# A change to a kernel

A Trainium2 kernel in raw Bass. Each change is traced through the code before it is run; then its result is given, and at the end why.

## The inputs

From the reference program:

~~~python
D_MODEL = 2048
BATCH = 1
SEQ = 256
DEPTH = 1
HEAD_DIM = 128
ATTN_WIDTH = 3 * D_MODEL // 4
N_ATTN_HEADS = ATTN_WIDTH // HEAD_DIM
ATTN_GROUPS = ((128, 1), (512, 4), (2048, 16))
N_GROUPS = len(ATTN_GROUPS)
HEADS_PER_GROUP = N_ATTN_HEADS // N_GROUPS
ATTN_OUT_WIDTH = HEADS_PER_GROUP * HEAD_DIM
BAND = 128
ROPE_THETA = 10000.0
POOL_WIDTH = D_MODEL // 4
POOL_WINDOWS = (2, 4, 8, 16)
POOL_GROUP = POOL_WIDTH // len(POOL_WINDOWS)
IN_WIDTH = 3 * ATTN_WIDTH + POOL_WIDTH + 2 * D_MODEL
PEER_HEADS = 8
PEER_QUERY_DIM = 256
PEER_HALF = PEER_QUERY_DIM // 2
PEER_N_KEYS = 128
PEER_N_EXPERTS = PEER_N_KEYS * PEER_N_KEYS
PEER_TOPK = 16
PEER_CHUNK = 128
EPS = 1e-6
CTX_LEN = 256
GRID_W = 64
DA_HEADS = 8
DA_HALF = HEAD_DIM // 2
MLA_HEADS = 8
MLA_NOPE = 128
MLA_ROPE = 64
MLA_V = 128
Q_RANK = 384
KV_RANK = 256
ROPE_DIM = 64
ROPE_BASE = 10000.0
D_FF = 5632
CONV_W = 3
N_MOD = 6
Q_BLOCK = 128
DA_WIDTH = DA_HEADS * HEAD_DIM
MLA_WIDTH = MLA_HEADS * MLA_V
def setup_inputs(seed=0):
    out = dict(first_inputs(seed))
    for name, value in second_inputs(seed + 1).items():
        if name != "x":
            out[name + "_2"] = value
    return out
def setup_inputs(seed=0):
    import zlib
    import numpy as np
    out = dict(_drawn_inputs(seed))
    spreads = {}
    factors = {'ada_b': 3.513,
     'norm1_g': 8.0,
     'pool_scale': 3.372,
     'norm2_g': 6.858,
     'final_g': 2.877,
     'norm1_w_2': 7.817,
     'q_norm_w_2': 8.0,
     'kv_norm_w_2': 8.0,
     'w_uq_2': 3.122,
     'lambda_q1_2': 4.538,
     'lambda_q2_2': 8.0,
     'lambda_k2_2': 8.0,
     'subln_w_2': 17.28,
     'norm2_w_2': 3.768,
     'conv_b_2': 8.0}
    for name, (base, spread) in spreads.items():
        noise = np.random.default_rng([zlib.crc32(name.encode()), seed]).standard_normal(out[name].shape)
        drawn = base * np.exp(spread * noise) if base else spread * noise
        out[name] = jnp.asarray(drawn.astype(out[name].dtype))
    for name, factor in factors.items():
        out[name] = (out[name] * factor).astype(out[name].dtype)
    return out
~~~

## The kernel

This version passes the check below. Parts that the changes do not touch are left out, as marked.

~~~python
from contextlib import ExitStack
import numpy as np
import concourse.bass as bass
from concourse import mybir
ALU = mybir.AluOpType
ACT = mybir.ActivationFunctionType
AX = mybir.AxisListType.X
F32 = mybir.dt.float32
F32R = mybir.dt.float32r
U32 = mybir.dt.uint32
BF16 = mybir.dt.bfloat16
P = 128
T = 256
D = 2048
# ... lines 15 to 19 left out
SLOTS = 4
# ... lines 21 to 34 left out
CTX = 256
TA = CTX + T
H2 = 8
# ... lines 38 to 41 left out
RING = 4
BANKS = 4
U = 8
PIECES = 4
APART = 64 / 1024
DEEP = 2 * PIECES
# ... lines 48 to 50 left out
ROW_SLOT = [r % 4 for r in range(16)] + [r % 2 for r in range(32)] + [(4, 5, 0, 1)[r % 4] for r in range(16)]
# ... lines 52 to 64 left out
PB = 4
OHT, OHB = 4, 4
TWO = 2
TILES = {}
_t = 0
for _name, _n in (("qk", 24), ("v", 12), ("gate", 36), ("branch", 8), ("wo", 16), ("wq", 16),
                  ("ahead", 16), ("first", 16), ("peer", 224), ("in2", 30), ("uq", 4), ("ukv", 2), ("wo2", 16), ("up", 88), ("down", 64)):
    TILES[_name] = _t
    _t += _n
OUTS = {}
_t = 0
for _name, _n in (("qk", 24), ("v", 12), ("gate", 40), ("branch", 32), ("wo", 16), ("wq", 16),
                  ("ahead", 16), ("first", 16), ("peer", 224), ("q2", 8), ("c2", 6), ("k2", 8), ("v2", 8), ("uq", 16), ("ukv", 16),
                  ("wo2", 16), ("up", 88), ("down", 16), ("end", 0)):
    OUTS[_name] = _t
    _t += _n
MIX_AFTER = 35
SPLIT, USED = {}, {}
# ... lines 83 to 89 stand in the diff
    _t += _tiles * _pieces
    _n += _tiles * _pieces - _outs
CONST = {}
_t = 0
for _name, _n in (("mask0", 3 * P), ("mask1", 3 * T), ("cos1", T), ("sin1", T), ("perm1", P),
# ... lines 95 to 120 left out
def before(name, what):
    ahead = NORMS[:NORM_AT[name]]
    if what == "squares":
        return sum(max(1, n[1] // 4) for n in ahead)
    if what == "scaled":
        return sum(n[1] for n in ahead)
    return sum(n[1] for n in ahead if n[4])
class Chain:
    def __init__(self, eng, sem):
        self.eng, self.sem, self.n, self.turn = eng, sem, 0, None
# ... lines 131 to 149 left out
def build_program(nc, A, out):
    with ExitStack() as ctx:
        def sb(name, shape, dt=F32):
            return ctx.enter_context(nc.sbuf_tensor(name, shape, dt))
        def sem(name):
            return ctx.enter_context(nc.semaphore(name))
# ... lines 156 to 158 left out
        ring = sb("ring", [P, RING, D])
# ... lines 160 to 176 left out
        ring_low = nc.alloc_sbuf_tensor_at("ring_low", [P, RING, D], F32R, offset=nc.lookup_mloc("ring").addr)[:]
        def split_room(name, kb, *shape):
            return nc.alloc_sbuf_tensor_at(name, [P, *shape], F32R, offset=arena_at + int(kb * 1024))[:]
        ps = ctx.enter_context(nc.psum_tensor("ps", [P, 8, 512], F32))
        gates_dram = nc.dram_tensor("gates_scratch", (NG, P, NBLK, 16 * BLK), F32, kind="Internal").ap()
        def room(kb, *shape, dt=F32):
            n = int(np.prod(shape))
            at = int(kb * 256)
# ... lines 185 to 253 left out
        WP = split_room("w_parts", 80 + APART, DEEP, PB * P)
# ... lines 255 to 259 left out
        X2 = nc.alloc_sbuf_tensor_at("x2", [P, KC, TA], F32, offset=arena_at + 81 * 1024)[:]
        X2L, X2H = split_room("x2_low", 81, KC, TA), split_room("x2_high", 49, KC, TA)
        W2 = split_room("w_parts_2", 113 + APART, DEEP, PB * P)
        q2 = room(0, H2, T)
        k2 = room(8, H2, TA)
        v2 = room(24, 4, H2 * P)
# ... lines 266 to 271 stand in the diff
        sq_q = spare2[:, 2 * TA:2 * TA + 3 * T].rearrange("p (a b) -> p a b", a=3)
        rope2 = [spare2[:, 2 * T * j:2 * T * (j + 1)].rearrange("p (a b) -> p a b", a=2) for j in range(2)]
        kn = room(72, H2, TA)
        qm = room(88, 2 * H2, T)
        mix = cb[:, :, :].rearrange("p a (b c) -> p (a b) c", c=T)
# ... lines 277 to 279 left out
        sq8 = room(16, H2, T)
        diag = room(24, 2 * H2, P)
        head_rms = rs[:, 0:2 * H2]
        ML, MH = split_room("heads_low", 16.5, KC, T), split_room("heads_high", 32.5, KC, T)
# ... lines 284 to 297 left out
        def in2_tile(n):
            for name, many in (("q2", 8), ("c2", 6), ("k2", 8), ("v2", 8)):
# ... lines 300 to 302 left out
        def at_free(stage_name, i, per, u, j):
            if stage_name == "down":
                n, p = u // 4, 3 * (u % 4) + j
                if p == 6:
                    return None, i * (per // 4) + (OUTS["down"] + n)
                return i * (11 * per // 4) + (3 + USED["down"] + 11 * n + (p - 6 if p >= 7 else p - 5)), None
            if stage_name == "branch":
                return None, OUTS["branch"] + PIECES * u + j + 1 - BRANCH_DEEP
# ... lines 311 to 316 stand in the diff
        a_slot = [sem(f"a_slot{j}") for j in range(6)]
        a_free = sem("a_free")
        x_in = sem("x_in")
        c_in = sem("c_in")
        const_in = sem("const_in")
# ... lines 322 to 339 left out
        scaled = sem("scaled")
# ... lines 341 to 389 left out
        sub_sum = sem("sub_sum")
        sub_var = sem("sub_var")
        sub_std = sem("sub_std")
        sub_diag = sem("sub_diag")
        sub_wide = sem("sub_wide")
# ... lines 395 to 400 stand in the diff
        out_done = sem("out_done")
        hi_ready = sem("hi_ready")
        lo_ready = sem("lo_ready")
        piece_used = sem("piece_used")
        xh_ready = sem("xh_ready")
# ... lines 406 to 409 left out
        def _(sp):
            def load(slot, src, made, n=D):
                if made is not None:
                    sp.wait_ge(acc_full, made)
                sp.dma_start(ring[:, slot % RING, 0:n], src).then_inc(w_slot[slot % RING], 16)
# ... lines 415 to 441 left out
            for t in range(8):
                load(t, A["w_branch"][t], 72 - RING + t + 1 if t < RING else OUTS["branch"] + 4 * (t - RING + 1))
                if t == RING - 1:
                    sp.wait_ge(acc_full, OUTS["branch"])
# ... lines 446 to 455 left out
            first = OUTS["peer"] + 1 - RING
# ... lines 457 to 460 left out
            first = OUTS["q2"] + 1 - RING
# ... lines 462 to 474 left out
            first = OUTS["up"] + 1 - RING
# ... lines 476 to 480 left out
            with sp.Fori(0, KC - 1) as i:
                for u in range(RING):
                    if u < 3:
                        sp.wait_ge(piece_used, i * 11 + (PIECES - 1 + USED["down"] + 3 * u + 3))
# ... lines 485 to 490 left out
        def _(pool_e):
            def ada_load(tile, slot, src):
                pool_e.wait_ge(a_free, tile + 1)
                pool_e.dma_start(ada[:, slot, :], src).then_inc(a_slot[slot], 16)
# ... lines 495 to 501 left out
            pool_e.wait_ge(acc_full, OUTS["branch"])
            for r in range(EARLY_ROWS, 64):
                if r == EARLY_ROWS + 2:
                    pool_e.wait_ge(acc_full, OUTS["wo"])
                row_load(r)
            pool_e.wait_ge(acc_full, OUTS["wq"])
# ... lines 508 to 521 left out
            def turn_loads(i, last=False):
                for u in range(LAST_DUAL + LAST_SINGLE if last else PER_TURN):
                    if last and u == 6:
                        pool_e.wait_ge(acc_full, OUTS["peer"] + 32 * (TURNS - 1) + 16)
# ... lines 526 to 534 left out
        def _(act):
            ch = Chain(act, act_done)
            def act_fn(*a, **k):
                return nc.scalar.activation(*a, **k)
            def norm(name, src, sqd, dst, shift=None, cols=T, high_to=None, also_high=None):
# ... lines 540 to 544 left out
                act_fn(rs[:, 0:cols], rs[:, 0:cols], ACT.Sqrt).then_inc(std_ready, 1)
# ... lines 546 to 576 left out
            def high(parts, stage_name, i, per, u, slot, n=PIECES * PB, pieces=PIECES, fresh=False, only=None):
                for j in range(pieces) if only is None else (only,):
                    w = min(PB, n - PB * j) * P
                    used, full = at_free(stage_name, i, per, u, j)
# ... lines 581 to 589 left out
            def tile_in(name, i, per, u):
                act.wait_ge(w_slot[u % RING], i * (16 * per // RING) + 16 * ((TILES[name] + u) // RING + 1))
# ... lines 592 to 641 left out
            for k in range(36):
# ... lines 643 to 649 left out
                else:
# ... lines 651 to 656 left out
                    to = ga[:, k - 4, :] if k < 20 else gb[:, k - 20, :]
# ... lines 658 to 724 left out
            for n in range(16):
# ... lines 726 to 729 left out
                act.wait_ge(acc_full, o + 1)
                act_fn(pq[:, n, :], ps[:, o % BANKS, 0:T], ACT.Copy).then_inc(acc_free, 1)
# ... lines 732 to 734 left out
            def hold(n):
                o = OUTS["ahead"] + n
                act.wait_ge(acc_full, o + 1)
                act_fn(held[:, n, :], ps[:, o % BANKS, 0:T], ACT.Gelu).then_inc(acc_free, 1)
            def spread(tb):
                act.wait_ge(topf_ready, tb + 1)
                for j in range(2):
                    act_fn(ids_wide[j], topf.rearrange("p (h s) k -> p h s k", s=2)[:, :, j, :].unsqueeze(3)
                           .broadcast_to([P, EH, TOPK, TOPK]), ACT.Copy).then_inc(ids_spread, 1)
            def soft(tb):
                act.wait_ge(cand_ready, tb + 1)
                act_fn(ids[:, 2, :].rearrange("p (h k) -> p h k", h=EH), cv, ACT.Exp).then_inc(gate_exp, 1)
            def turned(tb):
                act.wait_ge(ids_turned, tb + 1)
                act_fn(idT[:, :, tb * P:(tb + 1) * P], ps[:, 4, 0:3 * P].rearrange("p (a b) -> p a b", a=3),
                       ACT.Copy).then_inc(ids_copied, 1)
# ... lines 751 to 763 left out
            def gate_step(i, n):
                act.wait_ge(oh_dve, i * (2 * OHB) + (n + 1))
                for q in range(OHT):
                    tok = i * (2 * OHB * OHT) + (OHT * n + q)
                    ins = act_fn(oh2[n % OHB][:, q, :], oh2[n % OHB][:, q, :], ACT.Copy, scale=idT[:, 2, tok:tok + 1])
                ins.then_inc(oh_gated, 1)
            def block_turn(i, last=False):
                for j in range(2):
# ... lines 772 to 774 left out
                    for q in range(OHB):
# ... lines 776 to 779 left out
                        act_fn(stage[j][:, :, OHT * q:OHT * q + OHT],
                               ps[:, 4 + q, :].rearrange("p (t c) -> p c t", t=OHT), ACT.Copy).then_inc(g_copied, 1)
# ... lines 782 to 785 left out
                            tile_in("first", 0, 0, u)
# ... lines 787 to 791 left out
            def high_of_first(b):
                act.wait_ge(held_gated, (4, 5, 6, 8)[b])
                act_fn(FH[:, 4 * b:4 * b + 4, :], held[:, 4 * b:4 * b + 4, :], ACT.Copy).then_inc(first_high, 1)
# ... lines 795 to 801 left out
                    tile_in("first", 0, 0, u + 1)
# ... lines 803 to 810 left out
            def gelu(i, u):
                act.wait_ge(acc_full, i * 32 + (OUTS["peer"] + u + 1))
# ... lines 813 to 844 left out
            root("a2", scale=1.0 / D)
            act_fn(rs[:, T:2 * T], rs[:, T:2 * T], ACT.Sqrt).then_inc(root_first, 1)
            shift_high_pairs("a2", sq_h, X2[:, :, CTX:], X2H[:, :, CTX:], coef_f, mod2[:, 0:KC])
            def out_copy(o, to, n=T):
                act.wait_ge(acc_full, o + 1)
                src = ps[:, o % BANKS, 0:n]
                if len(to.shape) == 3:
                    src = src.rearrange("p (a b) -> p a b", a=to.shape[1])
                return act_fn(to, src, ACT.Copy)
# ... lines 854 to 859 stand in the diff
                if n + 1 < 30:
                    name, u = in2_tile(n + 1)
                    tile_in("in2", 0, 0, n + 1)
                    high(W2, name, 0, 0, u, (n + 1) % RING)
                if n == 2:
                    root("ctx")
# ... lines 866 to 871 stand in the diff
                    root_of("q", T)
                name, u = in2_tile(n - 1)
                bank_at = (OUTS[name] + u) % BANKS
                if name == "q2":
                    out_copy(OUTS[name] + u, q2[:, u, :]).then_inc(acc_free, 1)
                elif name == "k2":
                    out_copy(OUTS[name] + u, k2[:, u, :], TA).then_inc(acc_free, 1)
                elif name == "c2":
                    to = ckv[:, u, :] if u < 2 else kr if u == 2 else cq[:, u - 3, :]
                    out_copy(OUTS[name] + u, to, TA if u < 3 else T).then_inc(acc_free, 1)
                elif u % 2:
                    act.wait_ge(acc_full, OUTS[name] + u + 1)
                    act_fn(v2[:, :, (u // 2) * T:(u // 2 + 1) * T],
                           ps[:, bank_at - 1:bank_at + 1, :].rearrange("p a (b c) -> p (a b) c", c=T), ACT.Copy)\
                        .then_inc(acc_free, 2)
                if n == 15:
# ... lines 888 to 898 stand in the diff
                two = u < 16
                act.wait_ge(max_ready, 8 + 1 + u + 1)
                for j in range(2 if two else 1):
                    c = 4 * (u % 3) + j
                    ins = act_fn(prob[u % 3][:, j, :], ps[:, 2 * (u % 3) + j, :], ACT.Exp,
# ... lines 904 to 906 left out
            def stage_turn(u):
# ... lines 908 to 910 left out
                act_fn(wt2[u % 2], ps[:, 6, :], ACT.Copy).then_inc(pt_copied, 1)
            def stage_out(u):
                head, qb = u // 2, u % 2
                act.wait_ge(o_ready, 8 + u + 1)
                cols, src = slice(qb * P, (qb + 1) * P), ps[:, 7, (u % 2) * P:(u % 2 + 1) * P]
                if u >= 16:
                    act_fn(mix[:, head, cols], src, ACT.Copy).then_inc(mix_raw, 1)
                    act_fn(MH[:, head, cols], src, ACT.Copy).then_inc(o_copied, 1)
                else:
                    act_fn(mix[:, head, cols], src, ACT.Copy).then_inc(o_copied, 1)
            stage_exp(0)
            for s in range(32 + 1):
# ... lines 923 to 935 left out
                if s in (28, 29):
                    four = slice(4 * (s - 28), 4 * (s - 28) + 4)
                    act.wait_ge(mixed, 2 * (s - 27))
                    act_fn(MH[:, four, :], mix[:, four, :], ACT.Copy).then_inc(mix_high, 1)
# ... lines 940 to 942 left out
                        tile_in("wo2", 0, 0, u)
                    high(WO2, "wo2", 0, 0, u, u, only=j)
            for n in range(2, KC + 3):
                if n < 16:
                    tile_in("wo2", 0, 0, n)
# ... lines 948 to 953 left out
                if n >= 3:
                    c = n - 3
                    act.wait_ge(acc_free, BANKS + OUTS["wo2"] + c + 1)
# ... lines 957 to 959 left out
            def gate_row(i, p):
                act.wait_ge(acc_full, i * U + (OUTS["up"] + 2 * p + 1))
# ... lines 962 to 979 left out
            def down_high(i, u):
                act.wait_ge(w_slot[u % RING], i * (16 * 16 // RING) + 16 * ((TILES["down"] + u) // RING + 1))
# ... lines 982 to 1001 left out
        def _(pe):
            mm = nc.tensor.matmul
            ones, ident = cst("ones"), cst("ident")
            def bank(o):
                pe.wait_ge(acc_free, o + 1)
            def norm_sum(name, sqd, n, cols=T, b=4):
                for k in range(n):
                    if k % 4 == 0:
                        pe.wait_ge(squared, before(name, "squares") + k // 4 + 1)
                    ins = mm(ps[:, b, 0:cols], ones, sqd[:, k, :], start=(k == 0), stop=(k == n - 1))
                ins.then_inc(summed, 1)
            def blocks(to, slot, n, moving, at=0):
                for k in range(n):
                    ins = mm(to, ring[:, slot % RING, (at + k) * P:(at + k + 1) * P], moving(k),
                             start=(k == 0), stop=(k == n - 1))
                return ins
            def tokens_first(slot, b, src, n, tbs, at=0):
                for tb in range(tbs):
                    for k in range(n):
                        ins = mm(ps[:, b, tb * P:(tb + 1) * P], src[:, k, tb * P:(tb + 1) * P],
                                 ring[:, slot, (at + k) * P:(at + k + 1) * P], start=(k == 0), stop=(k == n - 1))
                return ins
            def piece(to, parts, m, wait, slot, at, first, n, high, low, k_all):
                pe.wait_ge(lo_ready, wait)
                for b in range(n):
                    k = first + b
                    w_high = parts[:, m, b * P:(b + 1) * P]
                    w_low = ring_low[:, slot, (at + b) * P:(at + b + 1) * P]
# ... lines 1030 to 1033 left out
            def split_tile(name, i, per, u, to, parts, high, low, slot=None):
                for j in range(PIECES):
# ... lines 1036 to 1038 left out
                    ins.then_inc(piece_used if j < PIECES - 1 else acc_full, 1)
            def split_pair(name, i, per, parts, to, high, low, x_low, halves=1, blocks=range(PIECES), ready=None,
                           by_turns=False):
                for j in blocks:
# ... lines 1043 to 1048 left out
                    for half in range(halves):
                        pe.wait_ge(xl_ready, x_low + (ready[j] if ready else halves * j + half + 1))
                        for t in range(2):
                            for b in range(n * half, n * half + n):
                                k = PB * j + b
                                w_high = parts[:, PIECES * t + j, b * P:(b + 1) * P]
# ... lines 1055 to 1092 left out
            def split_values(name, i, per, m, bank_of, parts, high, low, tbs, turn=0):
                for t in range(2):
                    u = 2 * m + t
                    for j in range(PIECES):
                        pe.wait_ge(lo_ready, i * (per * PIECES) + (16 + SPLIT[name] + PIECES * u + j + 1))
                        for tb in range(tbs):
                            to, tok = bank_of(tb), slice(tb * P, (tb + 1) * P)
                            for b in range(2):
                                k = 8 * t + 2 * j + b
                                cols = slice(b * 2 * P, (b + 1) * 2 * P)
                                w_high = parts[:, (PIECES * u + j) % DEEP, cols]
                                w_low = ring_low[:, (u + turn) % RING, j * PB * P + cols.start:j * PB * P + cols.stop]
                                mm(to, high[:, k, tok], w_high, start=(k == 0 and tb % 2 == 0), stop=False,
                                   skip_group_check=True)
                                mm(to, low[:, k, tok], w_high, start=False, stop=False, skip_group_check=True)
                                ins = mm(to, high[:, k, tok], w_low, start=False, stop=(k == KC - 1),
                                         skip_group_check=True)
# ... lines 1110 to 1113 left out
            for k in range(KC):
                pe.wait_ge(x1_ready, k + 1)
                for j in range(PIECES):
                    pe.wait_ge(lo_ready, 16 + SPLIT["qk"] + PIECES * k + j + 1)
                    for t in range(PB):
                        u = PB * j + t
                        to, cols = ps[:, u // 2, (u % 2) * T:(u % 2 + 1) * T], slice(t * P, (t + 1) * P)
                        w_high = W1[:, (PIECES * k + j) % DEEP, cols]
                        w_low = ring_low[:, k % RING, u * P:(u + 1) * P]
# ... lines 1123 to 1173 left out
            for k in range(36):
# ... lines 1175 to 1177 left out
                if k == MIX_AFTER:
                    pe.wait_ge(pooled, 1)
                    for g in range(4):
                        o = OUTS["gate"] + MIX_AFTER + 1 + g
                        bank(o)
                        mm(ps[:, o % BANKS, 0:T], mixw[:, g, :], pads[2][:, g, PAD:], start=True, stop=True)\
                            .then_inc(acc_full, 1)
# ... lines 1185 to 1194 left out
            for t in range(8):
                pe.wait_ge(branch_low, min(t, 1) + 1)
                for n in range(4):
                    o = OUTS["branch"] + 4 * t + n
                    bank(o)
                    piece(ps[:, o % BANKS, 0:T], WB, (PIECES * t + n) % BRANCH_DEEP,
                          16 + SPLIT["branch"] + PIECES * t + n + 1, t % RING, PB * n, 0, PB,
                          lambda c: BX[:, t % 2, 0, c, :], lambda c: BX[:, t % 2, 1, c, :], 4).then_inc(acc_full, 1)
# ... lines 1203 to 1226 left out
            def turn_ids(tb):
                pe.wait_ge(ids_ready, tb + 1)
                if tb:
                    pe.wait_ge(ids_copied, tb)
# ... lines 1231 to 1233 left out
            def ahead(u, ks=range(KC)):
                tile, o = TILES["ahead"] + u, OUTS["ahead"] + u
                if ks[0] == 0:
                    pe.wait_ge(w_slot[tile % RING], 16 * (tile // RING + 1))
# ... lines 1238 to 1241 left out
                if ks[-1] == KC - 1:
                    ins.then_inc(acc_full, 1)
# ... lines 1244 to 1260 left out
            for u in range(16):
                bank(OUTS["first"] + u)
                for j in range(PIECES):
                    if u == 0:
                        pe.wait_ge(at_ready, PB * (j + 1) + TWO)
# ... lines 1266 to 1268 left out
                    ins.then_inc(piece_used if j < PIECES - 1 else acc_full, 1)
            def expert_tile(i, u):
                pe.wait_ge(acc_free, i * 32 + (OUTS["peer"] + u + 1))
                xh, xl = (XH, XL) if u < 16 else (ATH, ATL)
                for j in range(PIECES):
                    if u == 16:
                        pe.wait_ge(at_ready, i * 16 + (16 + PB * (j + 1) + TWO))
# ... lines 1276 to 1278 left out
                    ins.then_inc(piece_used if j < PIECES - 1 else acc_full, 1)
# ... lines 1280 to 1305 left out
                split_tile("c2", 0, 0, n, ps[:, o % BANKS, 0:TA - lo], W2, lambda k: X2H[:, k, lo:],
                           lambda k: X2L[:, k, lo:], n % RING)
# ... lines 1308 to 1310 left out
                split_tile("k2", 0, 0, n, ps[:, o % BANKS, :], W2, lambda k: X2H[:, k, :], lambda k: X2L[:, k, :],
                           (14 + n) % RING)
# ... lines 1313 to 1315 left out
            def turn_rope(n):
                if n >= 2:
                    pe.wait_ge(roped, 12 + n - 1)
                src, w = rope_step(n)
                mm(ps[:, 4 + n % 2, 0:w], cst("perm2"), src, start=True, stop=True).then_inc(rotated, 1)
            for m in range(4):
                bank(OUTS["v2"] + 2 * m + 1)
                split_values("v2", 0, 0, m,
                             lambda tb: ps[:, (OUTS["v2"] + 2 * m + tb // 2) % BANKS, (tb % 2) * T:(tb % 2 + 1) * T],
                             W2, X2H, X2L, 4, turn=22)
                if m == 0:
                    pe.wait_ge(acc_free, BANKS + OUTS["v2"])
# ... lines 1328 to 1358 stand in the diff
                if u == 0:
                    pe.wait_ge(roped, 12 + 13)
                if u >= 3:
                    pe.wait_ge(exp_ready, 8 + u - 2)
                cols = slice(qb * P, (qb + 1) * P)
                if u < 16:
                    for j in range(2):
                        rows = slice(64 * j, 64 * j + 64)
                        ins = mm(ps[:, 2 * (u % 3) + j, :], q2[rows, h, cols], k2[rows, h, :], start=True, stop=True)
                else:
                    mm(ps[:, 2 * (u % 3), :], qm[:, h, cols], kn[:, h, :], start=True, stop=False)
# ... lines 1370 to 1389 left out
            def wo2_begun(*blocks):
                split_pair("wo2", 0, 0, WO2, [ps[:, (OUTS["wo2"] + t) % BANKS, 0:T] for t in range(2)],
                           lambda k: MH[:, k, :], lambda k: ML[:, k, :], X_LOW["ctx"] + 4, blocks=blocks,
                           ready=(2, 3, 3, 4))
# ... lines 1394 to 1396 left out
            for s in range(32 + 1):
# ... lines 1398 to 1403 left out
                if s in (19, 20):
                    b = s - 19
                    pe.wait_ge(sub_sq, b + 1)
                    for n in range(H2 * b, H2 * b + H2):
                        tok = slice(n % 2 * P, n % 2 * P + P)
# ... lines 1409 to 1426 left out
            def up_tiles(i, first):
                for u in range(first, U):
                    pe.wait_ge(acc_free, i * U + (OUTS["up"] + 2 * (u // 2) + 2))
                    for j in range(PIECES):
# ... lines 1431 to 1433 left out
                        ins.then_inc(piece_used if j < PIECES - 1 else acc_full, 1)
# ... lines 1435 to 1438 left out
            def down_tiles(i, last=False):
                for n in range(4):
                    pe.wait_ge(acc_free, i * 4 + (OUTS["down"] + n + 1))
                    for p in range(12):
# ... lines 1443 to 1449 left out
                        ins.then_inc(piece_used if p < 11 else acc_full, 1)
# ... lines 1451 to 1458 left out
        def _(dve):
            ch = Chain(dve, dve_done)
            vv = nc.vector
            def ada_static(tile, to):
                r = tile - 32
                at = row_room[ROW_SLOT[r]]
                dve.wait_ge(a_slot[ROW_SLOT[r]], 16 * (ROW_TURN[r] + 1))
                vv.tensor_tensor_reduce(at, at, cb[:, 0, :], 1.0, 0.0, ALU.mult, ALU.add, to).then_inc(a_free, 1)
            def norm(name, src, dst, gain, shift_cols=None, cols=T, b=4):
# ... lines 1468 to 1474 left out
                for k in range(n):
                    vv.scalar_tensor_tensor(dst[:, k, :], src[:, k, :], gain[:, k:k + 1], rs[:, 0:cols],
                                            ALU.mult, ALU.mult).then_inc(scaled, 1)
                dve.wait_ge(scaled, before(name, "scaled") + n)
            def gain_of(scale, g):
                ch.link(vv.scalar_tensor_tensor(coef[:], scale, 1.0, g, ALU.add, ALU.mult))
            def mean(name, b=4):
                dve.wait_ge(sum_ready, RUN[name] + 1)
                vv.tensor_scalar(rs[:, 0:T], ps[:, b, 0:T], 1.0 / D, EPS, ALU.mult, ALU.add).then_inc(mean_ready, 1)
# ... lines 1484 to 1486 left out
            def add_squares(name, c, ready, *squares):
                dve.wait_ge(sq_ready, SQUARES[name] + ready)
# ... lines 1489 to 1523 left out
            def low(parts, ready, u, slot, n=PIECES * PB, pieces=PIECES, some=None, deep=DEEP):
                for j in some or range(pieces):
                    w = min(PB, n - PB * j) * P
                    m = (pieces * u + j) % deep
                    cols = slice(j * PB * P, j * PB * P + w)
# ... lines 1529 to 1531 left out
            def low_wide(parts, ready, u, slot):
                for j in (0, 2):
                    m = (PIECES * u + j) % DEEP
                    cols = slice(j * PB * P, (j + 2) * PB * P)
# ... lines 1536 to 1588 left out
            at = 40
# ... lines 1590 to 1605 left out
            def pool_rows():
# ... lines 1607 to 1609 left out
                for level in range(4):
                    to = pads[1 + level % 2]
# ... lines 1612 to 1697 left out
            def row_of_next(r, junk, a_wait, dual=DUAL):
                m = r // 2 if r < 2 * dual else r - dual
                slot = m % 2
# ... lines 1701 to 1753 left out
            for n in range(2, 16 + 4):
                if n < 16:
                    low(WP, SPLIT["wq"] + PIECES * n + 1, n, n % RING)
                if n >= 4:
                    h, tb = (n - 4) // 2, n % 2
# ... lines 1759 to 1763 left out
            for tb in range(2):
                half = slice(tb * KC, (tb + 1) * KC)
# ... lines 1766 to 1823 left out
            for i in range(NBLK):
                for j in range(OHB):
                    tok = slice(i * 16 + OHT * j, i * 16 + OHT * (j + 1))
# ... lines 1827 to 1844 left out
            for u in range(1, 17):
# ... lines 1846 to 1850 left out
                dve.wait_ge(acc_full, o + 1)
# ... lines 1852 to 1855 left out
            def gated(i, u):
# ... lines 1857 to 1862 left out
                vv.tensor_tensor(ATL[:, u, :], g, ATH[:, u, :].bitcast(F32), ALU.subtract).then_inc(at_ready, 1)
                dve.wait_ge(at_ready, i * 16 + (16 + u + TWO + 1))
                dve.sem_inc(acc_free, 1)
            def expert_out(i, u):
                dve.wait_ge(acc_full, i * 32 + (OUTS["peer"] + 16 + u + 1))
# ... lines 1868 to 1920 left out
            def turn_rope(n):
                src, w = rope_step(n)
                m = w // T
                rope(n, 12 + n, 4 + n % 2, src, w, rope2[0][:, 0:m, :], rope2[1][:, 0:m, :],
                     both("cos2", m), both("sin2", m))
# ... lines 1926 to 1928 left out
            for n in range(2, 30):
# ... lines 1930 to 1945 left out
                if n == 19:
                    dve.wait_ge(final_ready, KC)
                    norm("kv", ckv, ckv, vc("kv_norm_w_2"), cols=TA)
                if n == 20:
                    norm("q", cq, cq, vc("q_norm_w_2"), b=5)
# ... lines 1951 to 1966 stand in the diff
            dve.wait_ge(acc_free, BANKS + OUTS["wo2"])
            def max2(u):
                two = 2 if u < 16 else 1
                b = 2 * (u % 3)
# ... lines 1971 to 2002 left out
            for s in range(32):
# ... lines 2004 to 2006 left out
                if s == 21:
                    dve.wait_ge(sub_sum, 2)
                    vv.tensor_scalar(head_rms, ps[:, 1, 0:2 * H2], 1.0 / P, EPS, ALU.mult, ALU.add).then_inc(sub_var, 1)
# ... lines 2010 to 2013 left out
                if s in (23, 24):
                    half = slice(H2 * (s - 23), H2 * (s - 23) + H2)
# ... lines 2016 to 2035 left out
            for n in range(1, 17):
                low(WO2 if n < 15 else WF, SPLIT["wo2"] + PIECES * (n + 1) + 1, n + 1, (n + 1) % RING)
                c, o = n - 1, OUTS["wo2"] + n - 1
                dve.wait_ge(acc_full, o + 1)
# ... lines 2040 to 2060 left out
            def hidden(i, p):
# ... lines 2062 to 2064 left out
                dve.wait_ge(acc_full, i * U + (o + 1))
# ... lines 2066 to 2086 left out
            def down_out(i, n):
                dve.wait_ge(acc_full, i * 4 + (OUTS["down"] + n + 1))
# ... lines 2089 to 2123 left out
def constants():
# ... lines 2125 to 2149 left out
    low = p % 32 < 16
# ... lines 2151 to 2156 left out
def kernel(**inputs):
# ... lines 2158 to 2173 left out
    def wide(w, n):
        t = tiled(w)
        return t.reshape(t.shape[0] // n, n, P, t.shape[2]).transpose(0, 2, 1, 3).reshape(-1, P, n * t.shape[2])
    wa, wp = wide(a["w_attn_branch"][0], 4), wide(a["w_pool_branch"][0], 4)
    w1, w2 = a["w_in"][0], a["w_in_2"][0]
    first = w1[:, :3072].reshape(D, 2, 3, SLOTS, P).transpose(0, 3, 1, 2, 4).reshape(D, 3072)
    w1 = np.concatenate([first, w1[:, 3072:]], axis=1)
    zeros = np.zeros((D, 64), np.float32)
    w2 = np.concatenate([w2[:, :3072], w2[:, 3456:3712], w2[:, 3712:], zeros, w2[:, 3072:3456]], axis=1)
    uq = a["w_uq_2"][0].reshape(384, H2, 192)
# ... lines 2184 to 2189 stand in the diff
        "x": chunks(a["x"][0]),
        "ctx": chunks(a["ctx_2"][0]),
        "c": spread(a["c"]),
        "c_2": spread(a["c_2"]),
        "c_ctx_2": spread(a["c_ctx_2"]),
        "const": constants(),
        "vec": np.concatenate(vectors, axis=1),
        "pool_mix": a["pool_mix"][0].transpose(1, 0, 2),
        "ada": np.concatenate([rows1, rows2[order]], axis=0),
        "w_in": np.concatenate([w1[:, :2048].reshape(KC, P, 16 * P), tiled(w1[:, 2048:3072]), tiled_values(w1[:, 3072:4608]), tiled(w1[:, 4608:])], axis=0),
        "w_branch": np.stack([wa, wp], axis=1).reshape(8, P, D),
        "w_out": tiled(a["w_out"][0]),
        "peer_wq": tiled(a["peer_wq"][0]),
        "keys": a["peer_keys"][0].transpose(3, 0, 1, 2).reshape(P, KC, NKEY),
        "peer_down": a["peer_down"][0].reshape(NKEY, NKEY, KC, P).transpose(1, 3, 2, 0).reshape(NKEY, P, D),
# ... lines 2205 to 2211 stand in the diff
        "w_down_2": down,
    }
    arrays = {k: np.ascontiguousarray(v) for k, v in arrays.items()}
    nc = bacc.Bacc("TRN2", target_bir_lowering=False, num_devices=1)
    A = {k: nc.dram_tensor(f"in_{k}", v.shape, F32, kind="ExternalInput").ap() for k, v in arrays.items()}
# ... lines 2217 to 2219 left out
    return r.results[0]["out"].transpose(2, 1, 0).reshape(1, T, D)
~~~

## The check

Each version is built for the chip and then run in the instruction-level simulator with its race detector on. The run must end, and the outputs must be finite and agree with the reference within bounds. A version can fail by a data race, a semaphore race, a deadlock, NaN or inf, wrong values, a read of memory that it has not written, or a refusal by the build. The simulator fills memory that was never written with NaN and refuses most reads of bytes that still belong to an earlier tile. The race detector takes semaphore waits and drains, with what follows from them, as order. Queue order serves between TensorE's matmuls and transposes, except in the row-tile case below; on another engine it does not order a compute instruction's write after an earlier compute instruction's read, whatever the distance. It also counts as data races, when nothing orders them, two engines on one PSUM bank and 32-partition quadrant, reads included; two matmuls from different row tiles of one tiling mode into one bank and quadrant; and two Pool instructions in which different Q7 cores both read or both write the same 16 partitions, the cores being counted from each operand's start partition. A wait on an engine's compute instruction covers its earlier compute instructions. Most reads of SBUF or PSUM bytes last written under another tensor's name are refused, padding included.

## Change 1, to the kernel above

~~~diff
--- before.py
+++ after.py
@@ -83,7 +83,8 @@
 _t = _n = 0
 for _name, _tiles, _pieces, _outs in (("qk", 24, 4, 24), ("v", 12, 4, 12), ("gate", 36, 4, 36), ("branch", 8, 4, 32), ("wo", 16, 4, 16),
                                       ("wq", 16, 4, 16), ("first", 16, 4, 16), ("peer", 224, 4, 224), ("q2", 8, 4, 8),
-                                      ("c2", 6, 4, 6), ("k2", 8, 4, 8), ("v2", 8, 4, 8), ("wo2", 16, 4, 16),
+                                      ("c2", 6, 4, 6), ("k2", 8, 4, 8), ("v2", 8, 4, 8), ("uq", 4, 3, 4), ("ukv", 2, 4, 8),
+                                      ("wo2", 16, 4, 16),
                                       ("up", 88, 4, 88),
                                       ("down", 64, 3, 16)):
     SPLIT[_name], USED[_name] = _t, _n
@@ -266,6 +267,8 @@
         cq = room(40, 3, T)
         ckv = room(43, 2, TA)
         kr = room(47, TA)
+        CKH, CKL = split_room("c_kv_high", 66, 2, TA), split_room("c_kv_low", 43, 2, TA)
+        CQH, CQL = split_room("c_q_high", 133.25, 3, T), split_room("c_q_low", 40, 3, T)
         vm = room(49 + 2 * APART, 4, H2 * P)
         spare2 = cb[:, 1, 64:]
         sq_kv = spare2[:, 0:2 * TA].rearrange("p (a b) -> p a b", a=2)
@@ -311,6 +314,16 @@
             if j == PIECES - 1:
                 return None, i * per + (OUTS[stage_name] + u - 1)
             return i * (3 * per) + (USED[stage_name] + 3 * u + j - 2), None
+        def lora_free(q):
+            if q < DEEP:
+                t, j = 6 + q // PIECES, q % PIECES
+                if j == PIECES - 1:
+                    return None, OUTS["v2"] + t + 1
+                return PIECES - 1 + USED["v2"] + 3 * t + j + 1, None
+            t, j = divmod(q - DEEP, 3)
+            if j == 2:
+                return None, OUTS["uq"] + 4 * (t + 1)
+            return PIECES - 1 + USED["uq"] + 2 * t + j + 1, None
         w_slot = [sem(f"w_slot{j}") for j in range(RING)]
         acc_full = sem("acc_full")
         acc_free = sem("acc_free")
@@ -395,6 +408,8 @@
         mixed = sem("mixed")
         mix_high = sem("mix_high")
         mix_raw = sem("mix_raw")
+        lora_high = sem("lora_high")
+        lora_low = sem("lora_low")
         g_row = sem("g_row")
         conv_ready = sem("conv_ready")
         silu_done = sem("silu_done")
@@ -854,6 +869,21 @@
             def root_of(name, cols):
                 act.wait_ge(var_ready, NORM_AT[name] + 1)
                 act_fn(rs[:, 0:cols], rs[:, 0:cols], ACT.Sqrt).then_inc(std_ready, 1)
+            def lora_piece(q, slot, cols):
+                used, full = lora_free(q)
+                if full is None:
+                    act.wait_ge(piece_used, used)
+                else:
+                    act.wait_ge(acc_full, full)
+                act_fn(W2[:, q % DEEP, :], ring[:, slot, cols:cols + PB * P], ACT.Copy).then_inc(hi_ready, 1)
+            def uq_high(t):
+                tile_in("uq", 0, 0, t)
+                for j in range(3):
+                    lora_piece(3 * t + j, (TILES["uq"] + t) % RING, j * PB * P)
+            def ukv_high(t):
+                tile_in("ukv", 0, 0, t)
+                for j in range(PIECES):
+                    lora_piece(12 + PIECES * t + j, (TILES["ukv"] + t) % RING, j * PB * P)
             for n in range(31):
                 if not n:
                     continue
@@ -866,6 +896,11 @@
                 if n in (4, 5):
                     shift_high("ctx", ctxT, X2[:, :, 0:CTX], X2H[:, :, 0:CTX], coef, modc[:, 0:KC],
                                range(2 * (n - 4), 2 * (n - 4) + 2))
+                if n in (29, 30):
+                    uq_high(n - 29)
+                if n == 22:
+                    act.wait_ge(scaled, before("q", "scaled") + 3)
+                    act_fn(CQH, cq, ACT.Copy).then_inc(lora_high, 1)
                 if n == 18:
                     root_of("kv", TA)
                 if n == 19:
@@ -888,11 +923,24 @@
                     act.wait_ge(acc_free, BANKS + OUTS["c2"] + 6)
                     act_fn(sq_kv, ckv, ACT.Square).then_inc(squared, 1)
                     act_fn(sq_q, cq, ACT.Square).then_inc(squared, 1)
-            for n in range(16):
-                out_copy(OUTS["uq"] + n, qm[:, (n + 8) % 16, :], T).then_inc(acc_free, 1)
-            for n in range(16):
-                to = kn[:, n, :] if n < 8 else vm[:, :, (n - 8) * P:(n - 7) * P]
-                out_copy(OUTS["ukv"] + n, to, TA).then_inc(acc_free, 1)
+            act.wait_ge(acc_full, OUTS["v2"] + 8)
+            act_fn(CKH, ckv, ACT.Copy).then_inc(lora_high, 1)
+            for t in range(4):
+                if t < 2:
+                    uq_high(t + 2)
+                else:
+                    ukv_high(t - 2)
+                for n in range(4 * t, 4 * t + 4):
+                    out_copy(OUTS["uq"] + n, qm[:, (n + 8) % 16, :], T).then_inc(acc_free, 1)
+            for n in range(8):
+                out_copy(OUTS["ukv"] + n, kn[:, n, :], TA).then_inc(acc_free, 1)
+            for p in range(4):
+                o = OUTS["ukv"] + 8 + 2 * p
+                assert o % 2 == 0
+                act.wait_ge(acc_full, o + 2)
+                act_fn(vm[:, :, p * T:(p + 1) * T],
+                       ps[:, o % BANKS:o % BANKS + 2, :].rearrange("p a (b c) -> p (a b) c", c=T), ACT.Copy)\
+                    .then_inc(acc_free, 2)
             act.wait_ge(max_ready, 8 + 1)
             act_fn(small[:, 12:14], small[:, 12:14], ACT.Exp).then_inc(lam_exp, 1)
             def stage_exp(u):
@@ -1328,31 +1376,62 @@
                     pe.wait_ge(var_ready, NORM_AT["q"] + 1)
                 turn_rope(2 * m)
                 turn_rope(2 * m + 1)
-            pe.wait_ge(scaled, before("q", "scaled") + 3)
+            def lora_block(to, q, first, b, slot, high, low, start, stop):
+                w_high = W2[:, q % DEEP, b * P:(b + 1) * P]
+                w_low = ring_low[:, slot, first + b * P:first + (b + 1) * P]
+                mm(to, w_high, high, start=start, stop=False, skip_group_check=True)
+                mm(to, w_high, low, start=False, stop=False, skip_group_check=True)
+                return mm(to, w_low, high, start=False, stop=stop, skip_group_check=True)
+            pe.wait_ge(lora_low, 1)
             for t in range(4):
-                tile = TILES["uq"] + t
-                pe.wait_ge(w_slot[tile % RING], 16 * (tile // RING + 1))
+                slot = (TILES["uq"] + t) % RING
                 for n in range(4):
                     o = OUTS["uq"] + 4 * t + n
                     bank(o)
-                    blocks(ps[:, o % BANKS, 0:T], tile, 3, lambda k: cq[:, k, :], at=3 * n).then_inc(acc_full, 1)
+                    for k in range(3):
+                        j, b = divmod(3 * n + k, PB)
+                        if b == 0:
+                            pe.wait_ge(lo_ready, 16 + SPLIT["uq"] + 3 * t + j + 1)
+                        ins = lora_block(ps[:, o % BANKS, 0:T], 3 * t + j, j * PB * P, b, slot,
+                                         CQH[:, k, :], CQL[:, k, :], k == 0, k == 2)
+                        if b == PB - 1 and j < 2:
+                            ins.then_inc(piece_used, 1)
+                            assert k < 2
+                    ins.then_inc(acc_full, 1)
                 if t == 1:
                     turn_rope(8)
                 if t > 1:
                     pe.wait_ge(acc_free, BANKS + OUTS["uq"] + 8)
                     turn_rope(2 * t + 5)
                     turn_rope(2 * t + 6)
-            for t in range(2):
-                tile = TILES["ukv"] + t
-                pe.wait_ge(w_slot[tile % RING], 16 * (tile // RING + 1))
-                for n in range(8):
-                    o = OUTS["ukv"] + 8 * t + n
-                    bank(o)
-                    if t == 0:
-                        ins = blocks(ps[:, o % BANKS, :], tile, 2, lambda k: ckv[:, k, :], at=2 * n)
-                    else:
-                        ins = tokens_first(tile % RING, o % BANKS, ckv, 2, 4, at=2 * n)
-                    ins.then_inc(acc_full, 1)
+            pe.wait_ge(lora_low, 2)
+            for n in range(8):
+                o = OUTS["ukv"] + n
+                bank(o)
+                if n % 2 == 0:
+                    pe.wait_ge(lo_ready, 16 + SPLIT["ukv"] + n // 2 + 1)
+                for half in range(2):
+                    cols = slice(half * T, (half + 1) * T)
+                    for k in range(2):
+                        ins = lora_block(ps[:, o % BANKS, cols], 12 + n // 2, n // 2 * PB * P, n % 2 * 2 + k,
+                                         TILES["ukv"] % RING, CKH[:, k, cols], CKL[:, k, cols],
+                                         k == 0 and half == 0, k == 1)
+                ins.then_inc(acc_full, 1)
+            slot = (TILES["ukv"] + 1) % RING
+            for p in range(4):
+                o = OUTS["ukv"] + 8 + 2 * p
+                bank(o + 1)
+                pe.wait_ge(lo_ready, 16 + SPLIT["ukv"] + PIECES + p + 1)
+                for tb in range(4):
+                    to, tok = ps[:, o % BANKS + tb // 2, tb % 2 * T:(tb % 2 + 1) * T], slice(tb * P, (tb + 1) * P)
+                    for k in range(2):
+                        w_high = W2[:, (12 + PIECES + p) % DEEP, k * T:(k + 1) * T]
+                        w_low = ring_low[:, slot, p * PB * P + k * T:p * PB * P + (k + 1) * T]
+                        mm(to, CKH[:, k, tok], w_high, start=(k == 0 and tb % 2 == 0), stop=False,
+                           skip_group_check=True)
+                        mm(to, CKL[:, k, tok], w_high, start=False, stop=False, skip_group_check=True)
+                        ins = mm(to, CKH[:, k, tok], w_low, start=False, stop=(k == 1), skip_group_check=True)
+                ins.then_inc(acc_full, 2)
             pe.wait_ge(acc_free, BANKS + OUTS["wo2"])
             def s2(u):
                 h, qb = (u // 2) % 8, u % 2
@@ -1951,16 +2030,38 @@
                 if n in (25, 27, 29):
                     turn_rope(n - 25)
                     turn_rope(n - 24)
+            def lora_lows(ready, q, slot, n):
+                for j in range(n):
+                    cols = slice(j * PB * P, (j + 1) * PB * P)
+                    dve.wait_ge(hi_ready, ready + j)
+                    vv.tensor_tensor(ring_low[:, slot, cols], ring[:, slot, cols],
+                                     W2[:, (q + j) % DEEP, :].bitcast(F32), ALU.subtract).then_inc(lo_ready, 1)
+            def uq_low(t):
+                lora_lows(SPLIT["uq"] + 3 * t + 1, 3 * t, (TILES["uq"] + t) % RING, 3)
+            def ukv_low(t):
+                lora_lows(SPLIT["ukv"] + PIECES * t + 1, 12 + PIECES * t, (TILES["ukv"] + t) % RING, PIECES)
+            dve.wait_ge(lora_high, 1)
+            vv.tensor_tensor(CQL, cq, CQH.bitcast(F32), ALU.subtract).then_inc(lora_low, 1)
+            uq_low(0)
             turn_rope(6)
+            uq_low(1)
             turn_rope(7)
+            dve.wait_ge(lora_high, 2)
+            vv.tensor_tensor(CKL, ckv, CKH.bitcast(F32), ALU.subtract).then_inc(lora_low, 1)
+            uq_low(2)
             for j in range(2):
                 ch.tick(vv.tensor_tensor_reduce(vc(f"lambda_q{j + 1}_2"), vc(f"lambda_q{j + 1}_2"),
                                                 vc(f"lambda_k{j + 1}_2"), 1.0, 0.0, ALU.mult, ALU.add,
                                                 small[:, 12 + j:13 + j]))
             ch.sync()
             dve.sem_inc(max_ready, 1)
-            for n in range(8, 13):
+            turn_rope(8)
+            uq_low(3)
+            turn_rope(9)
+            ukv_low(0)
+            for n in range(10, 13):
                 turn_rope(n)
+            ukv_low(1)
             dve.wait_ge(lam_exp, 1)
             ch.link(vv.tensor_tensor(small[:, 14:15], small[:, 13:14], small[:, 12:13], ALU.subtract))
             ch.link(vv.tensor_scalar(small[:, 14:15], small[:, 14:15], -LAMBDA_INIT, None, ALU.add))
@@ -2184,6 +2285,7 @@
     uq_rope = np.concatenate([uq[:, :, P:], np.zeros((384, H2, 64), np.float32)], axis=2)
     uq = np.concatenate([uq_rope.reshape(384, -1), uq[:, :, :P].reshape(384, -1)], axis=1)
     ukv = a["w_ukv_2"][0].reshape(256, H2, 2, P).transpose(0, 2, 1, 3).reshape(256, 2 * D // 2)
+    ukv_v = ukv[:, H2 * P:].reshape(2, P, 4, 2 * P).transpose(1, 2, 0, 3).reshape(1, P, D)
     up = a["w_up_2"][0].reshape(D, 2, FF, P).transpose(0, 2, 1, 3).reshape(D, 2 * FF * P)
     down = tiled(a["w_down_2"][0]).reshape(KC, P, 4, 11 * P).transpose(0, 2, 1, 3).reshape(4 * KC, P, 11 * P)
     arrays = {
@@ -2205,7 +2307,7 @@
         "peer_up": a["peer_up"][0].reshape(NKEY, NG, 16, KC, P).transpose(1, 3, 0, 2, 4).reshape(NKEY, P, D),
         "w_in_2": np.concatenate([tiled(w2[:, :1024]), tiled(w2[:, 3072:]), tiled(w2[:, 1024:2048]),
                                   tiled_values(w2[:, 2048:3072])], axis=0),
-        "w_ukv_2": wide(ukv, 8),
+        "w_ukv_2": np.concatenate([wide(ukv[:, :H2 * P], 8), ukv_v], axis=0),
         "w_uq_2": wide(uq, 4),
         "w_o_2": tiled(a["w_o_2"][0]),
         "w_up_2": tiled(up),
~~~

### Trace

1. Hunks in order.
- Table: "uq" (4 tiles, 3 pieces, 4 outs) and "ukv" (2, 4, 8) enter SPLIT and USED.
- Rooms: CKH/CKL at 66/43 KiB, CQH/CQL at 133.25/40.
- `lora_free`: when a W2 piece may be overwritten.
- Semaphores `lora_high`, `lora_low`.
- ACT helpers `lora_piece`, `uq_high`, `ukv_high`: read `ring`, write W2, increment `hi_ready`.
- ACT in2 loop: `uq_high` at n = 29 and 30, CQH at n = 22.
- ACT tail: CKH, the remaining highs, output copies; the last four V copies take two banks each.
- PE: three products per block from W2 and `ring_low`; the `w_slot` waits for uq and ukv are removed.
- DVE: lows into `ring_low`, CQL, CKL; ropes 8 to 12 interleaved.
- Host: `ukv_v` laid out as one 256-column piece set.

2. Bases by hand. TILES: qk 0, v 24, gate 36, branch 72, wo 80, wq 96, ahead 112, first 128, peer 144, in2 368, uq 398, ukv 402, wo2 404. OUTS: q2 396, c2 404, k2 410, v2 418, uq 426, ukv 442, wo2 458. With RING = 4, uq tiles 398 to 401 sit in slots 2, 3, 0, 1, ukv tiles 402 and 403 in slots 2, 3, and wo2 starts in slot 0.

3. Do the counters agree? uq adds 12 pieces and 12 - 4 = 8 to USED; ukv adds 8 pieces and 0. On PE, `if b == PB - 1 and j < 2` fires at 3n+k = 3 (n=1, k=0) and 7 (n=2, k=1), twice per tile, so 8 in total; ukv fires none. ACT gives 12 + 8 `hi_ready` and DVE the same number of `lo_ready`. wo2 and later names read the shifted tables, so the totals agree.

4. Is a W2 piece freed at the right count? q = 0..3 replace v2 tile 6, q = 4..7 replace tile 7, because v2 piece (4u+j)%8 puts tile 6 in 0..3. For q = 8, t=0, j=0 waits for 3 + USED["uq"] + 1, the first uq increment. For q = 10, j=2 waits for acc_full 430, the end of uq tile 0. For q = 19, t=3, j=2 waits for 442, the end of uq. All match the PE loop, so overwriting is closed by `lora_free`.

5. Weight arrival. PE formerly held `pe.wait_ge(w_slot[tile % RING], 16 * (tile // RING + 1))`. That wait is removed, and its replacement is ACT's `tile_in("uq", 0, 0, t)`, through `hi_ready` and then `lo_ready`. The body of `tile_in` reads `act.wait_ge(w_slot[u % RING], ... 16 * ((TILES[name] + u) // RING + 1))`. The semaphore is chosen by the local index u, not by TILES + u. That is harmless for in2 (368), first (128) and wo2 (404), each a multiple of 4. Is it harmless for 398?

6. uq t=0: the call waits on `w_slot[0]` for 16*(398//4+1) = 1600. Slot 0 is loaded by tiles 0, 4, ..., 396, and tile 396 is the hundredth, so 1600 is met by v2 tile 6. The read is `ring[:, slot, ...]` with slot = 398 % 4 = 2. Tile 398's arrival is announced on `w_slot[2]` reaching 1600, which this call does not wait for. t=1 is alike: it waits on `w_slot[1]` for 1600 (tile 397) and reads slot 3, tile 399.

7. Does some other edge order those reads after the DMA? `lora_piece` then waits for `piece_used` of v2 tile 6 or acc_full 425, both raised by PE. PE's v2 work waits on `lo_ready` for its own tiles; tile 394, the earlier tenant of slot 2, was ordered by an earlier count on `w_slot[2]`. The load of 398 is issued by SP once slot 2 is free, and it signals only `w_slot[2]`. The printed waits of DVE before `uq_low(0)` are `lora_high` and `hi_ready`, neither of which follows from that DMA. On ACT, tiles 390 to 397 bring waits up to count 1584 on slots 2 and 3. Nothing printed reaches 1600 on either before the read. The SP lines for uq loads are left out, but the issue of a load does not make its completion visible. The Trainium skill's DMA page states that only the full completion increment means the data landed, so issue order is no substitute.

8. So the DMA write of tile 398 into slot 2 and ACT's read of it are unordered. The next reader is affected as well: `lora_lows` reads `ring[:, slot, cols]` and writes `ring_low` in the same bytes, a write against the same unordered DMA.

9. Do the misdirected waits hang at t=2 and t=3? `uq_high(2)` waits on `w_slot[2]` for 16*(400//4+1) = 1616, which is tile 402's load. That load presumably waits for uq tile 0's four outputs; its SP line is unseen. PE can make outputs 426..429 with the four banks freed by v2, because uq pieces 0..2 are already prepared, so it need not hang. `uq_high(3)` waits on `w_slot[3]` for 1616, tile 403, after outputs 430..433, whose banks ACT's copies of t=0 freed. That moves too. For ukv, `w_slot[0]` at 1616 is tile 400's load, but 402 was already covered by the wait at t=2. Tile 400, read from slot 0, is covered by nothing on slot 0 beforehand.

10. Would values go wrong or a stale name be refused first? Tile 398 may be issued once v2 tile 4 is consumed, and ACT reads after tile 6's first piece, a whole tile of matmuls later. The load has probably landed in simulated time, so numbers may be right; the detector still sees no edge.

11. In-place CQL over `cq` and CKL over `ckv`: ACT reads first, and DVE waits `lora_high` 1 and 2; closed. CKH at 66..70 KiB lies in X2H (49..81); `act.wait_ge(acc_full, OUTS["v2"] + 8)` covers PE's last read, and kn starts at 72.

12. PSUM. For ukv K, `start` only at k=0, half=0 clears the bank's bits; the second half overwrites on clear bits, then accumulates. V pairs use even o: 450 gives banks 2 and 3, and `bank(o + 1)` waits for both. The tb%2 starts open each bank once. ACT's two-bank copy waits o + 2, so these close.

13. Layouts. Head n's blocks 2n, 2n+1 fall in piece n//2 at b = n%2*2+k, matching `wide(…, 8)`. `ukv_v` places piece p as two k-blocks of 256 columns, which the V loop reads at p*512 + k*256. Consistent.

14. Weighing: counts, layouts, PSUM groups and in-place splits hold. The fault is the semaphore index in `tile_in` with a base of 398, which leaves ACT's ring reads of uq tiles 398 and 399 without an order after their loads, on every schedule. A hang or wrong values rank below it. The forecast is a data race on `ring` slot 2, between the weight load of uq tile 0 and ACT's copy.

Verdict before the run: it fails with a data race (chance of passing: 4 in 100).

### Result

The version failed with a data race.

~~~text
RaceCondition: Single-core race (core 0)
READ(ring) without proper synchronization with prior op WRITE(ring) that updates w_slot2 to 1600, but this READ only waited on w_slot2 >= 1584. The prior op is SDMA packets on HWDGE queue of SP (qSPDynamicHW) engines 0,1,2,3,4,5,6,7,8,9,10,11,12,13,14,15 (#437 on engine 0).
Prior Instruction I-711 :  SP DMACopy wait:S[acc_full]>=423 out=[dt.float32@ring_set+4096:[[8192, 128], [1, 1536]]] in=[dt.float32@in_w_uq_2_set:[[1536, 128], [1, 1536]]] queue=qSPDynamicHW mode=Copy oob_is_err=True cce_op=AluOpType.bypass single_packet=False ant_dge_precooked=True  update:S[w_slot2]+=16
Current Instruction I-4796 : ACT Activation wait:S[piece_used]>=1120 out=[dt.float32r@w_parts_2_68_set:[[4096, 128], [1, 512]]] in=[dt.float32@ring_set+4096:[[8192, 128], [1, 512]], 0, 1, 0] func=ActivationFunctionType.Copy  update:S[hi_ready]++1
~~~

## Trying a fix

Steps 5 to 8 found it: `I-711` loads `uq` tile 398 into slot 2 and raises `w_slot2` to 1600, while ACT's copy `I-4796` holds only 1584 there. `tile_in` must index the semaphore by the global tile, which also mends the other `uq` and `ukv` calls.

~~~diff
--- before.py
+++ after.py
@@ -604,5 +604,6 @@
                         .then_inc(hi_ready, 1)
             def tile_in(name, i, per, u):
-                act.wait_ge(w_slot[u % RING], i * (16 * per // RING) + 16 * ((TILES[name] + u) // RING + 1))
+                act.wait_ge(w_slot[(TILES[name] + u) % RING],
+                            i * (16 * per // RING) + 16 * ((TILES[name] + u) // RING + 1))
             act.wait_ge(c_in, 16)
             act_fn(cb[:, 0, :], cb[:, 0, :], ACT.Silu).then_inc(c_silu, 1)
~~~

Tiles 398 to 403 now wait on slots 2, 3, 0, 1, 2, 3 for 1600, 1600, 1616, 1616, 1616, 1616, the counts of their own loads. Every other base is a multiple of 4, so those waits stay the same. The loads need outputs that PE can finish first, so no cycle appears. What remains is a hidden second fault, most likely in the room at 133.25 KiB, whose neighbours are left out, or in a left-out load's wait. Chance of passing: 77 in 100.

The patched version passed the check.

The run passed, so the indexed wait cures the fault for tile 398. It undoes no part of the change, and the only order it adds is each tile's own load before its read. The `uq` and `ukv` calls were not tested apart, and the patched version was not run on a chip. The forecast's claim that PE can finish first what the loads need rested on left-out SP lines; the run ended without a deadlock.

## Why change 1 failed

The deciding rule is in the Trainium skill's DMA page: only the full completion increment shows that the data landed. Before the change, PE waited on `w_slot[tile % RING]` ahead of its uq and ukv matmuls, with semaphore and count both taken from the tile number. On a chip, stale weights could be read, although the load may be issued a whole v2 tile before the read, which may often hide it (not run).

The trace in hindsight. The forecast before the first run was right. Steps 5 and 6 decided it, and steps 7 and 8 drew the missing order. Step 7's counts are those of the message, and step 10's claim that the load is issued after v2 tile 4 fits the load's wait for acc_full >= 423 (418 + 5). Steps 7 and 9 rested on left-out SP lines; the message settles that for tile 398 only. The race on tile 399, and the misdirected waits for 400 and 401 (`uq_high(3)` waits on `w_slot[3]` but reads slot 1), were never reported by a run. In the patched version `tile_in` covers all four uq tiles and both ukv tiles. Its pass also settles that the counts, layouts and PSUM groups of steps 3, 4 and 11 to 13 pass the check, and that the room at 133.25 KiB hid no second fault that the check finds.

To carry over. When a ring helper that picks its semaphore by a local index is called for a new stage, check that the stage's base tile is a multiple of the ring size; otherwise compare the slot waited on with the slot read.
